# Reload schedule for the row-kept activations, program-order pins on side work on the tensor and scalar engines, and shifted deferral counts around retention and cross-attention

A Trainium2 kernel in Tile, reviewed for correctness before it was run.

## The reference

~~~python
import jax, jax.numpy as jnp
from jax import lax
import numpy as np
D_MODEL = 2048
BATCH = 1
SEQ = 256
DEPTH = 1
N_MEM = 256
RET_HEADS = 8
RET_QK_DIM = 128
RET_V_DIM = 256
D_RET_QK = RET_HEADS * RET_QK_DIM
D_RET_V = RET_HEADS * RET_V_DIM
RET_CHUNK = 128
RNN_WIDTH = D_MODEL
RNN_BLOCKS = 16
RNN_BLOCK = RNN_WIDTH // RNN_BLOCKS
RNN_CONV = 4
RG_C = 8.0
XA_HEADS = 4
XA_HEAD_DIM = D_MODEL // XA_HEADS
D_FF = 5632
FFN_CONV = 3
ROPE_BASE = 10000.0
NORM_EPS = 1e-6
GN_EPS = 1e-5
MAX_POS_OFFSET = 1024
kernel_name = "hybrid_retention_rglru_gated_merge"
def rmsnorm(x, w):
    xf = x.astype(jnp.float32)
    y = xf * lax.rsqrt(jnp.mean(xf * xf, axis=-1, keepdims=True) + NORM_EPS)
    return (y * w.astype(jnp.float32)).astype(x.dtype)
def rotary(x, positions):
    d = x.shape[-1]
    half = d // 2
    inv_freq = ROPE_BASE ** (-jnp.arange(0, half, dtype=jnp.float32) * 2.0 / d)
    ang = positions.astype(jnp.float32)[..., None] * inv_freq
    cos = jnp.cos(ang)[:, :, None, :].astype(x.dtype)
    sin = jnp.sin(ang)[:, :, None, :].astype(x.dtype)
    x1, x2 = x[..., :half], x[..., half:]
    return jnp.concatenate([x1 * cos - x2 * sin, x2 * cos + x1 * sin], axis=-1)
def causal_dwconv(x, w, bias):
    k, c = w.shape
    y = lax.conv_general_dilated(
        x, w[:, None, :].astype(x.dtype), window_strides=(1,), padding=((k - 1, 0),),
        dimension_numbers=("NWC", "WIO", "NWC"), feature_group_count=c)
    return y + bias.astype(x.dtype)
def chunkwise_retention(q, k, v):
    dtype = v.dtype
    q = q.astype(jnp.float32)
    k = k.astype(jnp.float32)
    v = v.astype(jnp.float32)
    b, s, h, dk = q.shape
    dv = v.shape[-1]
    n = RET_CHUNK
    c = s // n
    log_gamma = jnp.log1p(-(2.0 ** (-5.0 - jnp.arange(h, dtype=jnp.float32))))
    idx = jnp.arange(n, dtype=jnp.float32)
    rel = idx[:, None] - idx[None, :]
    causal = rel >= 0
    d_intra = jnp.where(causal[None], jnp.exp(log_gamma[:, None, None] * jnp.where(causal, rel, 0.0)[None]), 0.0)
    q_decay = jnp.exp(log_gamma[None, :] * (idx[:, None] + 1.0))
    k_decay = jnp.exp(log_gamma[None, :] * (n - 1.0 - idx[:, None]))
    chunk_decay = jnp.exp(log_gamma * n)
    qc = q.reshape(b, c, n, h, dk)
    kc = k.reshape(b, c, n, h, dk)
    vc = v.reshape(b, c, n, h, dv)
    scores = jnp.einsum("bcnhd,bcmhd->bchnm", qc, kc) * d_intra
    inner = jnp.einsum("bchnm,bcmhe->bcnhe", scores, vc)
    kv = jnp.einsum("bcmhd,bcmhe->bchde", kc * k_decay[None, None, :, :, None], vc)
    def step(state, kv_c):
        return state * chunk_decay[None, :, None, None] + kv_c, state
    init = jnp.zeros((b, h, dk, dv), jnp.float32)
    _, prev = lax.scan(step, init, jnp.moveaxis(kv, 1, 0))
    prev = jnp.moveaxis(prev, 0, 1)
    cross = jnp.einsum("bcnhd,bchde->bcnhe", qc * q_decay[None, None, :, :, None], prev)
    return (inner + cross).reshape(b, s, h, dv).astype(dtype)
def head_groupnorm(x, w):
    xf = x.astype(jnp.float32)
    mu = jnp.mean(xf, axis=-1, keepdims=True)
    xc = xf - mu
    var = jnp.mean(xc * xc, axis=-1, keepdims=True)
    y = xc * lax.rsqrt(var + GN_EPS) * w.astype(jnp.float32).reshape(x.shape[2], x.shape[3])
    return y.astype(x.dtype)
def rg_lru(xr, w_a, b_a, w_x, b_x, lam):
    b, s, w = xr.shape
    xb = xr.reshape(b, s, RNN_BLOCKS, RNN_BLOCK)
    gate_r = jax.nn.sigmoid(jnp.einsum("bsgi,gij->bsgj", xb, w_a).reshape(b, s, w) + b_a)
    gate_i = jax.nn.sigmoid(jnp.einsum("bsgi,gij->bsgj", xb, w_x).reshape(b, s, w) + b_x)
    log_a = -RG_C * gate_r.astype(jnp.float32) * jax.nn.softplus(-lam.astype(jnp.float32))
    a = jnp.exp(log_a)
    u = jnp.sqrt(-jnp.expm1(2.0 * log_a)) * (gate_i * xr).astype(jnp.float32)
    def combine(left, right):
        a_l, b_l = left
        a_r, b_r = right
        return a_l * a_r, a_r * b_l + b_r
    _, hseq = lax.associative_scan(combine, (a, u), axis=1)
    return hseq.astype(xr.dtype)
def memory_cross_attention(hn, mem_n, w_q, w_k, w_v, w_o):
    b, s, _ = hn.shape
    m = mem_n.shape[1]
    q = (hn @ w_q).reshape(b, s, XA_HEADS, XA_HEAD_DIM)
    k = (mem_n @ w_k).reshape(b, m, XA_HEADS, XA_HEAD_DIM)
    v = (mem_n @ w_v).reshape(b, m, XA_HEADS, XA_HEAD_DIM)
    logits = jnp.einsum("bshd,bmhd->bhsm", q, k).astype(jnp.float32) * (XA_HEAD_DIM ** -0.5)
    p = jax.nn.softmax(logits, axis=-1).astype(v.dtype)
    o = jnp.einsum("bhsm,bmhd->bshd", p, v).reshape(b, s, D_MODEL)
    return o @ w_o
def conv_gated_ffn(hn, w_up, conv_w, conv_b, w_down):
    up = causal_dwconv(hn @ w_up, conv_w, conv_b)
    gate, val = jnp.split(up, 2, axis=-1)
    return (jax.nn.silu(gate) * val) @ w_down
def setup_inputs(seed: int = 0) -> dict:
    key = jax.random.key(seed)
    ks = jax.random.split(key, 32)
    f32 = jnp.float32
    d_in = 2 * D_RET_QK + 2 * D_RET_V + 2 * RNN_WIDTH + 2 * D_MODEL
    def dense(k, shape, fan_in, scale=1.0):
        return jax.random.normal(k, shape, f32) * (scale * fan_in ** -0.5)
    def gain(k, shape):
        return 1.0 + 0.02 * jax.random.normal(k, shape, f32)
    def bias(k, shape):
        return 0.01 * jax.random.normal(k, shape, f32)
    u = jax.random.uniform(ks[10], (DEPTH, RNN_WIDTH), f32, 0.9, 0.999)
    start = jax.random.randint(ks[2], (BATCH, 1), 0, MAX_POS_OFFSET, dtype=jnp.int32)
    return {
        "x": jax.random.normal(ks[0], (BATCH, SEQ, D_MODEL), f32),
        "mem": jax.random.normal(ks[1], (BATCH, N_MEM, D_MODEL), f32),
        "positions": start + jnp.arange(SEQ, dtype=jnp.int32)[None, :],
        "norm_mix_w": gain(ks[3], (DEPTH, D_MODEL)),
        "w_in": dense(ks[4], (DEPTH, D_MODEL, d_in), D_MODEL),
        "ret_gn_w": gain(ks[5], (DEPTH, D_RET_V)),
        "rnn_conv_w": dense(ks[6], (DEPTH, RNN_CONV, RNN_WIDTH), RNN_CONV),
        "rnn_conv_b": bias(ks[7], (DEPTH, RNN_WIDTH)),
        "rg_w_a": dense(ks[8], (DEPTH, RNN_BLOCKS, RNN_BLOCK, RNN_BLOCK), RNN_BLOCK),
        "rg_b_a": bias(ks[9], (DEPTH, RNN_WIDTH)),
        "rg_w_x": dense(ks[11], (DEPTH, RNN_BLOCKS, RNN_BLOCK, RNN_BLOCK), RNN_BLOCK),
        "rg_b_x": bias(ks[12], (DEPTH, RNN_WIDTH)),
        "rg_lambda": jnp.log(u) - jnp.log1p(-u),
        "w_proj_ret": dense(ks[13], (DEPTH, D_RET_V, D_MODEL), D_RET_V),
        "w_proj_rnn": dense(ks[14], (DEPTH, RNN_WIDTH, D_MODEL), RNN_WIDTH),
        "w_mix_out": dense(ks[15], (DEPTH, D_MODEL, D_MODEL), D_MODEL, 0.5),
        "norm_xa_w": gain(ks[16], (DEPTH, D_MODEL)),
        "norm_mem_w": gain(ks[17], (DEPTH, D_MODEL)),
        "xa_w_q": dense(ks[18], (DEPTH, D_MODEL, D_MODEL), D_MODEL),
        "xa_w_k": dense(ks[19], (DEPTH, D_MODEL, D_MODEL), D_MODEL),
        "xa_w_v": dense(ks[20], (DEPTH, D_MODEL, D_MODEL), D_MODEL),
        "xa_w_o": dense(ks[21], (DEPTH, D_MODEL, D_MODEL), D_MODEL, 0.5),
        "norm_ffn_w": gain(ks[22], (DEPTH, D_MODEL)),
        "ffn_w_up": dense(ks[23], (DEPTH, D_MODEL, 2 * D_FF), D_MODEL),
        "ffn_conv_w": dense(ks[24], (DEPTH, FFN_CONV, 2 * D_FF), FFN_CONV),
        "ffn_conv_b": bias(ks[25], (DEPTH, 2 * D_FF)),
        "ffn_w_down": dense(ks[26], (DEPTH, D_FF, D_MODEL), D_FF, 0.5),
        "final_norm_w": gain(ks[27], (D_MODEL,)),
    }
def reference(x, mem, positions, norm_mix_w, w_in, ret_gn_w, rnn_conv_w, rnn_conv_b,
              rg_w_a, rg_b_a, rg_w_x, rg_b_x, rg_lambda, w_proj_ret, w_proj_rnn, w_mix_out,
              norm_xa_w, norm_mem_w, xa_w_q, xa_w_k, xa_w_v, xa_w_o,
              norm_ffn_w, ffn_w_up, ffn_conv_w, ffn_conv_b, ffn_w_down, final_norm_w):
    b, s, _ = x.shape
    sizes = [D_RET_QK, D_RET_QK, D_RET_V, D_RET_V, RNN_WIDTH, RNN_WIDTH, D_MODEL, D_MODEL]
    offsets = [int(o) for o in np.cumsum(sizes)[:-1]]
    h = x
    for l in range(DEPTH):
        hn = rmsnorm(h, norm_mix_w[l])
        q, k, v, g_ret, xr, yr, g_a, g_b = jnp.split(hn @ w_in[l], offsets, axis=-1)
        q = rotary(q.reshape(b, s, RET_HEADS, RET_QK_DIM), positions)
        k = rotary(k.reshape(b, s, RET_HEADS, RET_QK_DIM), positions) * (RET_QK_DIM ** -0.5)
        v = v.reshape(b, s, RET_HEADS, RET_V_DIM)
        ret = head_groupnorm(chunkwise_retention(q, k, v), ret_gn_w[l]).reshape(b, s, D_RET_V)
        ret_out = jax.nn.silu(g_ret) * ret
        xr = causal_dwconv(xr, rnn_conv_w[l], rnn_conv_b[l])
        hr = rg_lru(xr, rg_w_a[l], rg_b_a[l], rg_w_x[l], rg_b_x[l], rg_lambda[l])
        rnn_out = jax.nn.gelu(yr) * hr
        merged = (jax.nn.sigmoid(g_a) * (ret_out @ w_proj_ret[l])
                  + jax.nn.sigmoid(g_b) * (rnn_out @ w_proj_rnn[l]))
        h = h + merged @ w_mix_out[l]
        hn = rmsnorm(h, norm_xa_w[l])
        mem_n = rmsnorm(mem, norm_mem_w[l])
        h = h + memory_cross_attention(hn, mem_n, xa_w_q[l], xa_w_k[l], xa_w_v[l], xa_w_o[l])
        hn = rmsnorm(h, norm_ffn_w[l])
        h = h + conv_gated_ffn(hn, ffn_w_up[l], ffn_conv_w[l], ffn_conv_b[l], ffn_w_down[l])
    return rmsnorm(h, final_norm_w)
_drawn_inputs = setup_inputs
def setup_inputs(seed=0):
    import zlib
    import numpy as np
    out = dict(_drawn_inputs(seed))
    spreads = {}
    factors = {'norm_mix_w': 7.754,
     'ret_gn_w': 8.0,
     'rnn_conv_b': 8.0,
     'rg_b_a': 39.434,
     'rg_b_x': 29.796,
     'norm_xa_w': 8.0,
     'norm_mem_w': 8.0,
     'norm_ffn_w': 20.173,
     'ffn_conv_b': 40.672,
     'final_norm_w': 7.972}
    for name, (base, spread) in spreads.items():
        noise = np.random.default_rng([zlib.crc32(name.encode()), seed]).standard_normal(out[name].shape)
        drawn = base * np.exp(spread * noise) if base else spread * noise
        out[name] = __import__('jax').numpy.asarray(drawn.astype(out[name].dtype))
    for name, factor in factors.items():
        out[name] = (out[name] * factor).astype(out[name].dtype)
    return out
~~~

## The kernel before

This version passed the check below.

Parts that the change does not touch are left out, as marked.

~~~python
from contextlib import ExitStack
import numpy as np
import concourse.bass as bass
import concourse.tile as tile
from concourse import mybir
from concourse._compat import with_exitstack
F32 = mybir.dt.float32
F32R = mybir.dt.float32r
I32 = mybir.dt.int32
U16 = mybir.dt.uint16
AF = mybir.ActivationFunctionType
ALU = mybir.AluOpType
AX = mybir.AxisListType
P = 128
D = 2048
S = 256
NT = D // P
HEADS = 8
DK = 128
DV = 256
XH = 4
XD = D // XH
FF = 5632
NF = FF // P
BW = 512
KC = 4
KH = 2
RAW_BUFS = 6
PART_BUFS = 3
AHEAD = 2
WARM = 8
URGENT = 5
EPS = 1e-6
GN_EPS = 1e-5
FF_PARTS = [4, 4, 3]
O_Q, O_K, O_V, O_G = 0, 1024, 2048, 4096
O_XR, O_YR, O_GA, O_GB = 6144, 8192, 10240, 12288
C_ID, C_INVF, C_SIGN, C_DEC = 0, 128, 129, 130
C_WIDTH = 130 + HEADS * S
# ... lines 40 to 84 left out
RESIDUAL = {"w_mix_out": ((0, 1), (2,), (3,)), "xa_w_v": ((0, 1), (2,), (3,)), "xa_w_o": ((0, 1), (2, 3))}
PAIR_UNITS = [
# ... lines 87 to 141 left out
):
    nc = tc.nc
    act, dve, pe, pool, sp = nc.scalar, nc.vector, nc.tensor, nc.gpsimd, nc.sync
    cp = ctx.enter_context(tc.tile_pool(name="cp", bufs=1))
    wp = ctx.enter_context(tc.tile_pool(name="wp", bufs=2))
    bp = ctx.enter_context(tc.tile_pool(name="bp", bufs=24))
    tp = ctx.enter_context(tc.tile_pool(name="tp", bufs=10))
    sp_ = ctx.enter_context(tc.tile_pool(name="sp", bufs=2))
    pm = ctx.enter_context(tc.tile_pool(name="pm", bufs=3, space=bass.MemoryType.PSUM))
    px = ctx.enter_context(tc.tile_pool(name="px", bufs=2, space=bass.MemoryType.PSUM))
    dp = ctx.enter_context(tc.tile_pool(name="dp", bufs=1, space=bass.MemoryType.DRAM))
# ... lines 153 to 156 left out
    def big(shape, dt=F32, s="b"):
        return bp.tile(shape, dt, tag="big", name=nm(s))
    def tmp(s="t"):
        return tp.tile([P, 2, S], F32, tag="tmp", name=nm(s))
    def acc():
        return pm.tile([P, 2, BW], F32, tag="acc", name=nm("acc"))
    def small(shape=(P, 2, S)):
        return px.tile(list(shape), F32, tag="sm", name=nm("sm"))
    def load_rows(src, c, cs=slice(0, BW), t=None):
        if t is None:
            t = big([P, 2, BW], s="nat")
# ... lines 168 to 171 left out
    pa = cp.tile([P, P], F32, name="pa")
    pb = cp.tile([P, 80], F32, name="pb")
    pf = cp.tile([P, 4, NF2], F32, name="pf")
    act.dma_start(out=pa[:, 0:16], in_=by_feature[:, 0:16])
    cid = cp.tile([P, C_DEC], F32, name="cid")
# ... lines 177 to 179 left out
    ones = cp.tile([P, P], F32, name="ones")
    dve.memset(ones, 1.0)
    mhalf = cp.tile([P, 8], F32, name="mhalf")
    dve.memset(mhalf, -0.5)
    early = sp_.tile([P, 1], F32, tag="pt3", bufs=2, name="early")
    act.activation(early, ones[:, 0:1], AF.Identity, scale=ones[:, 1:2])
    warm = px.tile([P, 2, S], F32, tag="sm", name="warm")
# ... lines 187 to 201 left out
    def prefetch(n):
        while len(ahead) < n and taken[0] < len(stream):
# ... lines 204 to 207 left out
            if op == "new":
                raw = wp.tile([P, KC, BW], F32, tag="raw", bufs=RAW_BUFS, name=nm("raw"))
# ... lines 210 to 231 left out
            hi = wp.tile([P, KC, BW], F32R, tag="hi", bufs=PART_BUFS, name=nm("hi"))
            lo = wp.tile([P, KC, BW], F32R, tag="lo", bufs=PART_BUFS, name=nm("lo"))
# ... lines 234 to 322 left out
    def pair_products(w, row, st, ss, c0, c1, out):
# ... lines 324 to 340 left out
        for kind, parts in units(*e):
            if kind in rows:
                k0, *to = rows[kind]
                ops = [
                    [halves(st[(k0 + k) // 2], k % 2, slice(tt * P, (tt + 1) * P)) for k in range(KC)]
                    for tt in range(2)
                ]
                run(to, ops, parts)
            else:
                o, t, j, tt = where[kind]
                if t == "a":
                    ops = [halves(st[k], j, slice(tt * P, (tt + 1) * P)) for k in range(KC)]
                else:
                    ops = [(ss[k][:, 0, j * P : (j + 1) * P], ss[k][:, 1, j * P : (j + 1) * P]) for k in range(KC)]
                run(((o, names[kind]),), (ops,), parts)
# ... lines 356 to 374 left out
    def pair_out(w, st, ss, c0, r=None):
        o0, o1 = (big([P, 2, BW], s="o") for _ in range(2))
        if r is not None:
            neg = sp_.tile([P, 2], F32, tag="neg", name=nm("neg"))
            dve.tensor_scalar_mul(neg, r, -1.0)
        def copy(o, i, tt):
            if r is None:
                act.copy(o, i)
            else:
                act.mul(o, i, r[:, tt : tt + 1])
        def add(o, i):
            if r is None:
                dve.tensor_tensor(out=o, in0=o, in1=i, op=ALU.add)
            else:
                for tt in range(2):
                    dve.scalar_tensor_tensor(
# ... lines 391 to 393 left out
        def less(o, i, tt):
            if r is None:
                dve.tensor_tensor(out=o, in0=o, in1=i, op=ALU.subtract)
            else:
                dve.scalar_tensor_tensor(
                    out=o, in0=i, scalar=neg[:, tt : tt + 1], in1=o, op0=ALU.mult, op1=ALU.add
                )
        def out(kind, x, z, yu, rw):
            if kind == "q1":
                copy(o0[:, 0, :], x, 0)
            elif kind == "q5":
                for tt in range(2):
                    copy(o1[:, tt, :], z, tt)
                later(3, lambda: add(o1, rw))
            elif kind == "q6":
                less(o1[:, 0, :], x, 0)
            elif kind == "q7":
                copy(o0[:, 1, :], x, 1)
                less(o1[:, 1, :], x, 1)
            elif kind == "p3":
                add(o0, yu)
        pair_products(w, 0, st, ss, c0, c0 + BW, out)
        return o0, o1
    def sums(src, scale=None):
        t = big([P, 2, BW], F32R, s="ss")
        m = tmp("sm")
        f = m.rearrange("p a n -> p (a n)")
# ... lines 421 to 423 left out
        dve.tensor_tensor(out=s2, in0=s1, in1=a11, op=ALU.subtract)
        dve.tensor_tensor(out=s3, in0=a11, in1=a21, op=ALU.subtract)
        dve.tensor_tensor(out=s4, in0=a12, in1=s2, op=ALU.add)
        if scale is None:
            act.copy(t[:, 0, :], f)
            dve.tensor_tensor(out=t[:, 1, :], in0=f, in1=t[:, 0, :].bitcast(F32), op=ALU.subtract)
        else:
            act.mul(t[:, 0, :], f, scale)
            dve.scalar_tensor_tensor(
                out=t[:, 1, :], in0=f, scalar=scale, in1=t[:, 0, :].bitcast(F32), op0=ALU.mult, op1=ALU.subtract
            )
        return t
    def product(o, l, r, start, stop):
        for i, (a, b) in enumerate(((l[0], r[0]), (l[0], r[1]), (l[1], r[0]))):
            pe.matmul(o, a, b, start=start and i == 0, stop=stop and i == 2, skip_group_check=True)
    def halves(t, j, cs=slice(0, S)):
        return t[:, j, cs], t[:, j, S + cs.start : S + cs.stop]
    def transposed(rows):
        for k in range(0, rows.shape[2], 2 * P):
            t = small()
            for j in range(2):
                for tt in range(2):
                    pe.transpose(
                        t[:, j, tt * P : (tt + 1) * P], rows[:, tt, k + j * P : k + (j + 1) * P], ident
                    )
            yield t
    def joined(a, s="j"):
        c = tmp("c")
        o = tmp(s)
        with tc.high_priority(URGENT):
            act.copy(c, a[:, :, S:BW])
            dve.tensor_tensor(out=o, in0=a[:, :, 0:S], in1=c, op=ALU.add)
        return o
    def split_pair(src, scale=None):
        t = big([P, 2, BW], F32R, s="s")
        if scale is None:
            act.copy(t[:, :, 0:S], src)
            dve.tensor_tensor(out=t[:, :, S:BW], in0=src, in1=t[:, :, 0:S].bitcast(F32), op=ALU.subtract)
        else:
            act.mul(t[:, :, 0:S], src, scale)
            dve.scalar_tensor_tensor(
# ... lines 465 to 468 left out
    def split_rows(a, r):
        hi, lo = (big([P, 2, BW], F32R, s="v") for _ in range(2))
        for tt in range(2):
            c = r[:, tt : tt + 1]
# ... lines 473 to 477 left out
        return hi, lo
    def split_cols(src, wcol):
        t = big([P, 2, BW], F32R, s="s")
        for j in range(2):
            act.activation(t[:, j, 0:S], src[:, j, :], AF.Identity, scale=wcol(j))
            dve.scalar_tensor_tensor(
                out=t[:, j, S:BW], in0=src[:, j, :], scalar=wcol(j), in1=t[:, j, 0:S].bitcast(F32),
                op0=ALU.mult, op1=ALU.subtract,
            )
        return t
    half_rs0 = cp.tile([P, 2], F32, name="half_rs0")
# ... lines 489 to 494 left out
    def spread_tokens(r):
        diag = tmp("diag")
        bc = small((P, S))
        for tt in range(2):
            dve.tensor_scalar_mul(diag[:, 0, tt * P : (tt + 1) * P], ident, r[:, tt : tt + 1])
            pe.matmul(
                bc[:, tt * P : (tt + 1) * P], ones, diag[:, 0, tt * P : (tt + 1) * P], start=True, stop=True
            )
        act.copy(rsb, bc)
    def rsqrt_small(ap, n, scale, eps):
        v = sp_.tile([P, n], F32, tag="rv", bufs=4, name=nm("rv"))
        dve.tensor_scalar(out=v, in0=ap, scalar1=scale, scalar2=eps, op0=ALU.mult, op1=ALU.add)
        o = sp_.tile([P, n], F32, tag="ro", bufs=5, name=nm("ro"))
        pool.tensor_tensor(out=o, in0=v, in1=mhalf[:, 0:n], op=ALU.pow)
        return o
    class Pairs(list):
        def __init__(self, src, wcol, summed=False):
            self.src, self.wcol, self.raw = src, wcol, []
            self.summed, self.sums = summed, []
        def load(self, n):
            while len(self.raw) < n:
                k2 = len(self.raw)
                t = tmp("xt")
                src = self.src[:, 2 * k2 : 2 * k2 + 2, :]
                if k2 == 0 and self is xs:
                    sp.dma_start(out=t[:, 0, :], in_=src[:, 0, :])
                    self.rest = (t[:, 1, :], src[:, 1, :])
                else:
                    sp.dma_start(out=t, in_=src)
                self.raw.append(t)
        def __getitem__(self, i):
            while len(self) <= i:
                k2 = len(self)
                self.load(min(NT // 2, k2 + 2))
                t = self.raw[k2]
                if self.summed and k2 < KC:
                    for j in range(2):
                        act.activation(t[:, j, :], t[:, j, :], AF.Identity, scale=self.wcol(2 * k2 + j))
                    self.append(split_pair(t))
                    self.sums.append(sums(t))
                else:
                    self.append(split_cols(t, lambda j: self.wcol(2 * k2 + j)))
            return list.__getitem__(self, i)
    xs = Pairs(x_t, p_mix)
    qjoin = [joined(t, "q") for t in gemm_t("w_in", 0, xs, NT, O_Q)]
    posi = big([P, S], I32, s="posi")
    sp.dma_start(out=posi, in_=positions[0].partition_broadcast(P))
    def rms(rows, pin=False):
        ss = sp_.tile([P, 2, 4], F32, tag="ss0", name=nm("ss"))
        for c in range(4):
            for tt in range(2):
                junk = tp.tile([P, BW], F32, tag="tmp", name=nm("junk"))
                i = act.activation(junk, rows[c][:, tt, :], AF.Square, accum_out=ss[:, tt, c : c + 1])
                if pin:
                    tc.keep_in_program_order(i)
        var = sp_.tile([P, 2], F32, tag="var", name=nm("var"))
        dve.tensor_reduce(out=var, in_=ss, axis=AX.X, op=ALU.add)
        return rsqrt_small(var, 2, 1.0 / D, EPS)
    rs0 = rms(xin, pin=True)
    dve.tensor_scalar_mul(half_rs0, rs0, 0.5)
    rsb = cp.tile([P, S], F32, name="rsb")
# ... lines 556 to 562 left out
    cos = cp.tile([P, S], F32, name="cos")
    sin = cp.tile([P, S], F32, name="sin")
    TWO_PI = 2.0 * np.pi
# ... lines 566 to 568 left out
    MAGIC = 12582912.0
# ... lines 570 to 587 left out
    def rotated(qs_):
        o = []
        cb = cos[:, None, :].to_broadcast([P, 2, S])
        for pr in range(2):
# ... lines 592 to 599 left out
            dve.tensor_add(ta, ta, tb)
            o.append(split_pair(ta))
        return o
    class Kept(list):
        def __init__(self, name, scale=None, summed=True):
            self.rows = dp.tile([NT // 2, P, 2, S], F32, name=name)
            self.scale, self.stored, self.sums, self.summed = scale, 0, [], summed
        def store(self, t):
            sp.dma_start(out=self.rows[self.stored], in_=t)
            self.stored += 1
        def __getitem__(self, i):
            while len(self) <= i:
                assert len(self) < self.stored
                t = tmp("kt")
                sp.dma_start(out=t, in_=self.rows[len(self)])
                self.append(split_pair(t, self.scale))
                if self.summed and len(self) <= KC:
                    self.sums.append(sums(t, self.scale))
            return list.__getitem__(self, i)
    def words(t):
        return t.bitcast(U16).rearrange("p t (w two) -> p t w two", two=2)
    def planes(t, rows, cs=slice(0, BW)):
        for i in range(2):
            act.copy(t[:, :, i, cs], words(rows)[:, :, :, 1 - i])
    def join_planes(d, pr):
        t = tmp("jp")
        for i in range(2):
            act.copy(words(t)[:, :, :, 1 - i], d[:, i, 2 * pr : 2 * pr + 2, :])
        return t
    class KeptRows(list):
        def __init__(self, name, wcol=None):
            self.rows = dp.tile([4, S, 2 * BW], U16, name=name)
            self.wcol, self.sums, self.turned = wcol, [], None
        def store(self, b, t):
            sp.dma_start(
                out=self.rows[b].rearrange("(t p) c -> p t c", p=P), in_=t.rearrange("p t a w -> p t (a w)")
            )
        def __getitem__(self, i):
            while len(self) <= i:
                k = len(self)
                if k % 2 == 0:
                    self.turned = big([P, 2, KC, S], U16, s="d")
                    sp.dma_start_transpose(
                        out=self.turned.rearrange("p a c s -> p (a c) s"), in_=self.rows[k // 2]
                    )
                t = join_planes(self.turned, k % 2)
                if self.wcol is not None:
                    for j in range(2):
                        act.activation(t[:, j, :], t[:, j, :], AF.Identity, scale=self.wcol(2 * k + j))
                self.append(split_pair(t))
                if self.wcol is not None and len(self) <= KC:
                    self.sums.append(sums(t))
            return list.__getitem__(self, i)
    ret = KeptRows("ret", lambda i: half_gn[:, i : i + 1])
    head_rows = [None]
    def finish_head(g, hh, raw):
        if hh % 2 == 0:
            head_rows[0] = big([P, 2, 2, BW], U16, s="hr")
        planes(head_rows[0], raw, slice((hh % 2) * DV, (hh % 2 + 1) * DV))
        if hh % 2 == 1:
            ret.store(2 * g + hh // 2, head_rows[0])
    def retain(g, qr, kr, vs, dec, gates):
        stats = sp_.tile([P, 8, 2], F32, tag="mv", name=nm("mv"))
        raws = []
        def scores(hh):
            sc = small((P, 384))
            k, q = kr[hh // 2], qr[hh // 2]
            product(sc[:, 0:S], halves(k, hh % 2, slice(0, P)), halves(q, hh % 2), True, True)
            late = slice(P, S)
            product(sc[:, S : S + P], halves(k, hh % 2, late), halves(q, hh % 2, late), True, True)
            pr_ = tp.tile([P, 384], F32, tag="tmp", name=nm("pret"))
            dve.tensor_tensor(out=pr_[:, 0:S], in0=sc[:, 0:S], in1=dec[:, hh, :], op=ALU.mult)
            dve.tensor_tensor(out=pr_[:, S:384], in0=sc[:, S:384], in1=dec[:, hh, 0:P], op=ALU.mult)
            phi, plo = (tp.tile([P, 384], F32R, tag="tmp", name=nm("ps")) for _ in range(2))
            act.copy(phi, pr_)
            dve.tensor_tensor(out=plo, in0=pr_, in1=phi.bitcast(F32), op=ALU.subtract)
            later(0, lambda: values(hh, phi, plo))
        def values(hh, phi, plo):
            vc = slice((hh % 2) * DV, (hh % 2 + 1) * DV)
            v0, v1 = ([t[:, tt, vc] for t in vs[hh // 2]] for tt in range(2))
            p0, p1, p2 = ([t[:, c * P : (c + 1) * P] for t in (phi, plo)] for c in range(3))
            ro = small()
            product(ro[:, 0, :], p0, v0, True, True)
            product(ro[:, 1, :], p1, v0, True, False)
            product(ro[:, 1, :], p2, v1, False, True)
            bn = sp_.tile([P, 2, 6], F32, tag="bn", name=nm("bn"))
            rc = tmp("rc")
            act.copy(rc, ro)
            for tt in range(2):
                dve.bn_stats(out=bn[:, tt, :], in_=rc[:, tt, :])
                dve.bn_aggr(out=stats[:, 2 * hh + tt, :], in_=bn[:, tt, :])
            raws.append(rc)
            if hh == 3:
                later(1, rsqrt)
        def rsqrt():
            rstd = rsqrt_small(stats[:, :, 1], 8, 1.0, GN_EPS).rearrange("p (h t) -> p h t", t=2)
            later(1, lambda: normalise(rstd))
        def normalise(rstd):
            for tt in range(2):
                dve.tensor_scalar_mul(rstd[:, :, tt], rstd[:, :, tt], rs0[:, tt : tt + 1])
            for hh in range(4):
                for tt in range(2):
                    y = raws[hh][:, tt, :]
                    dve.scalar_tensor_tensor(
                        out=y, in0=y, scalar=stats[:, 2 * hh + tt, 0:1],
                        in1=gates[hh // 2][:, tt, (hh % 2) * DV : (hh % 2 + 1) * DV],
                        op0=ALU.subtract, op1=ALU.mult,
                    )
                    act.mul(y, y, rstd[:, hh, tt : tt + 1])
                later(1 + hh // 2, lambda hh=hh: finish_head(g, hh, raws[hh]))
        for hh in range(4):
            later(hh if hh < 3 else 5, lambda hh=hh: scores(hh))
    xs_sums = []
    def sum_x(i):
        t = tmp("xt")
        sp.dma_start(out=t, in_=x_t[:, 2 * i : 2 * i + 2, :])
        for j in range(2):
            act.activation(t[:, j, :], t[:, j, :], AF.Identity, scale=p_mix(2 * i + j))
        xs_sums.append(sums(t))
    def head_gate(a, t):
        for tt in range(2):
# ... lines 721 to 723 left out
    for g in range(2):
        dec = big([P, 4, S], s="dec")
        vs, turned = [], []
        for b, o in enumerate((O_Q, O_K)):
            a = qjoin if g == b == 0 else [joined(t, "q") for t in gemm_t("w_in", 0, xs, NT, o + g * BW)]
            if b == 0:
                sp.dma_start(
                    out=dec,
                    in_=consts[:, C_DEC + g * 4 * S : C_DEC + (g + 1) * 4 * S].rearrange("p (h s) -> p h s", s=S),
                )
            if g > 0:
                turned.append(rotated(a))
                if b == 0:
                    vs += [split_rows(v, rs0) for v in pair_out("w_in", xs, xs_sums, O_V + 1024)]
            else:
                if b == 1:
                    turned.append(rotated(a))
                    for i in range(KC):
                        later(i, lambda i=i: sum_x(i))
                v = gemm_n("w_in", 0, xs, NT, O_V + b * BW)
                if b == 0:
                    turned.append(rotated(a))
                vs.append(split_rows(v, rs0))
        qr, kr = turned
        gates = [head_gate(a, big([P, 2, BW], s="gate")) for a in pair_out("w_in", xs, xs_sums, O_G + g * 1024)]
        retain(g, qr, kr, vs, dec, gates)
    lam = pb[:, 0:16]
    def sm16(s):
        return cp.tile([P, 16], F32, name=s)
    lt = tmp("lt")
    l_abs, l_z, l_s, l_s2, l_p = (lt[:, 0, 16 * i : 16 * i + 16] for i in range(5))
    dve.scalar_tensor_tensor(out=l_abs, in0=lam, scalar=-1.0, in1=lam, op0=ALU.mult, op1=ALU.max)
    act.activation(l_z, l_abs, AF.Exp, scale=-1.0)
    dve.tensor_scalar_add(l_s, l_z, 2.0)
    dve.reciprocal(l_s, l_s)
# ... lines 759 to 772 left out
    K0 = float(np.sqrt(2.0 / np.pi))
    rnn = Kept("rnn", 0.5, False)
    def recur(b, rgw, xr, gl):
        aa, tt_, ti = big([P, 4, S], s="aa"), big([P, 4, S], s="tt"), big([P, 4, S], s="ti")
        def gates(j):
            t = 4 * b + j
            c1 = slice(t, t + 1)
            gp = small()
            for i in range(2):
                pe.matmul(gp[:, i, :], rgw[:, i, j, :], xr[:, j, :], start=True, stop=True)
            tr = tp.tile([P, S], F32, tag="tr", bufs=2, name=nm("tr"))
            act.activation(tr, gp[:, 0, :], AF.Tanh, scale=0.5, bias=half_ba[:, c1])
# ... lines 785 to 787 left out
        def weigh():
            for pr in range(2):
                cs = slice(2 * pr, 2 * pr + 2)
                a2 = tmp("a2")
                dve.tensor_tensor(out=a2, in0=aa[:, cs, :], in1=aa[:, cs, :], op=ALU.mult)
                dve.scalar_tensor_tensor(
                    out=tt_[:, cs, :], in0=a2, scalar=1.0, in1=tt_[:, cs, :], op0=ALU.add, op1=ALU.mult
                )
            act.activation(tt_, tt_, AF.Sqrt, scale=0.25)
# ... lines 797 to 799 left out
        def scan():
# ... lines 801 to 804 left out
            for pr in range(2):
                o = tmp("rn")
                cs = slice(2 * pr, 2 * pr + 2)
                dve.tensor_tensor(out=o, in0=xr[:, cs, :], in1=gl[:, cs, :], op=ALU.mult)
                rnn.store(o)
        for j in range(4):
            later(j // 2, lambda j=j: gates(j))
        for n, fn in zip((2, 3, 4) if b < 3 else (6, 11, 17), (weigh, drive, scan)):
            later(n, fn)
    def recurrent(b):
        rgw = big([P, 2, 4, P], s="rgw")
        for i, src in enumerate((rg_w_a, rg_w_x)):
            sp.dma_start(out=rgw[:, i], in_=src[0, 4 * b : 4 * b + 4].rearrange("g i j -> i g j"))
        xr = big([P, 4, S], s="xr")
        for pr, a in enumerate(gemm_t("w_in", 0, xs, NT, O_XR + b * BW)):
            z = scaled(a, "xz")
            for j in range(2):
# ... lines 822 to 824 left out
                for s in range(1, 4):
# ... lines 826 to 828 left out
                    )
        gl = big([P, 4, S], s="gl")
        for pr, a in enumerate(gemm_t("w_in", 0, xs, NT, O_YR + b * BW)):
            y = scaled(a, "yz")
            y2, th = tmp("y2"), tmp("yt")
# ... lines 834 to 842 left out
    def turn_merged(m, pr):
        for t in transposed(m[:, :, pr * S : (pr + 1) * S]):
            if len(merged) < KC:
                c = tmp("mt")
                act.mul(c, t, 0.5)
                merged.append(split_pair(c))
                merged_sums.append(sums(c))
            else:
                merged.append(split_pair(t, 0.5))
    for b in range(4):
        recurrent(b)
    sig = []
    def gate(t, a):
        for tt in range(2):
            act.activation(t[:, tt, :], a[:, tt, :], AF.Tanh, scale=half_rs0[:, tt : tt + 1])
        sig.append(t)
    for c, b in ((O_GA, 0), (O_GA, 2), (O_GB, 0)):
        for t in pair_out("w_in", xs, xs_sums, c + b * BW):
            gate(t, t)
    for b in (2, 3):
        for i in range(2 * b - 2):
            later(i, lambda i=(i if b == 2 else i + 2): ret[i])
        gate(big([P, 2, BW], s="sig"), gemm_n("w_in", 0, xs, NT, O_GB + b * BW))
    for i in range(6, 8):
        later(i - 6, lambda i=i: ret[i])
    def gated(t, z):
        dve.scalar_tensor_tensor(out=t, in0=t, scalar=1.0, in1=z, op0=ALU.add, op1=ALU.mult)
    for b in (0, 2):
        if b == 2:
            for i in range(KC):
                later(7 + i, lambda i=i: rnn[i])
        for i, z in enumerate(pair_out("w_proj_ret", ret, ret.sums, b * BW)):
            gated(sig[b + i], z)
    for b in range(4):
        m = sig[4 + b]
        gated(m, gemm_n("w_proj_rnn", 0, rnn, NT, b * BW))
        dve.tensor_add(m, m, sig[b])
        for pr in range(2):
            later(pr, lambda m=m, pr=pr: turn_merged(m, pr))
    hrow = [load_rows(x, c) for c in range(2)]
    ms = Pairs(mem_t, p_mem, True)
    def residual(w, st, ssum, out, osum, wcol, steps=None):
        ss = sp_.tile([P, 2, 4], F32, tag="ss0", name=nm("ss"))
        for bs in RESIDUAL[w]:
            if steps:
                steps(bs[0])
            if len(bs) > 1:
                pair_add(w, 0, st, ssum, bs[0] * BW, bs[1] * BW, hrow[bs[0]], hrow[bs[1]])
            else:
                h = hrow[bs[0]]
                dve.tensor_add(h, h, gemm_n(w, 0, st, NT, bs[0] * BW))
            for i, b in enumerate(bs):
                squares(hrow[b], ss, b)
                for pr in range(2):
                    later(i if bs[0] and len(bs) > 1 else 2 * i + pr, lambda b=b, pr=pr: turn(b, pr, out, osum, wcol))
        return ss
    def turn(b, pr, out, osum, wcol):
        with tc.high_priority(URGENT):
            turn_rows(hrow[b][:, :, pr * S : (pr + 1) * S], 4 * b + 2 * pr, out, osum, wcol)
    def turn_rows(rows, i, out, osum, wcol):
        for t in transposed(rows):
            if osum is not None and len(out) < KC:
                c = tmp("tc")
                for j in range(2):
                    act.activation(c[:, j, :], t[:, j, :], AF.Identity, scale=wcol(i + j))
                out.append(split_pair(c))
                osum.append(sums(c))
            else:
                out.append(split_cols(t, lambda j: wcol(i + j)))
    def squares(y, ss, i):
        for tt in range(2):
            square(y[:, tt, :], ss[:, tt, i : i + 1])
    def square(y, o):
        junk = tp.tile([P, BW], F32, tag="tmp", name=nm("junk"))
        act.activation(junk[:, 0 : y.shape[1]], y, AF.Square, accum_out=o)
    def rstd_rows(ss):
        var = sp_.tile([P, 2], F32, tag="var", name=nm("var"))
# ... lines 920 to 922 left out
    ssm = sp_.tile([P, 2, 4], F32, tag="ss0", name="ssm")
# ... lines 924 to 935 left out
    hkept = dp.tile([4, P, 2, BW], F32, name="hkept")
    for b in range(4):
        sp.dma_start(out=hkept[b], in_=hrow[b])
    lscale = sp_.tile([P, 2], F32, tag="ls", name="lscale")
    dve.tensor_scalar_mul(lscale, rstd_rows(ss1), float(XD**-0.5))
    pTs, done = [], [0]
    def softmax(q, k):
        lg = small()
        for tt in range(2):
            for i in range(4):
                product(
                    lg[:, tt, :], halves(q[i // 2], i % 2, slice(tt * P, (tt + 1) * P)),
                    halves(k[i // 2], i % 2), i == 0, i == 3,
                )
        mx, nb, sm, rsm = (sp_.tile([P, 2], F32, tag=f"sx{i}", name=nm("sx")) for i in range(4))
        dve.tensor_reduce(out=mx, in_=lg, axis=AX.X, op=ALU.max)
        dve.scalar_tensor_tensor(out=nb, in0=mx, scalar=-1.0, in1=lscale, op0=ALU.mult, op1=ALU.mult)
        pr_ = tmp("prob")
        for tt in range(2):
            c1 = slice(tt, tt + 1)
            act.activation(
                pr_[:, tt, :], lg[:, tt, :], AF.Exp, scale=lscale[:, c1], bias=nb[:, c1], accum_out=sm[:, c1]
            )
        dve.reciprocal(rsm, sm)
        for tt in range(2):
            dve.tensor_scalar_mul(pr_[:, tt, :], pr_[:, tt, :], rsm[:, tt : tt + 1])
        later(1, lambda: transpose_probs(pr_))
    def transpose_probs(pr_):
        t = small()
        for kt in range(2):
            for tt in range(2):
                pe.transpose(t[:, kt, tt * P : (tt + 1) * P], pr_[:, tt, kt * P : (kt + 1) * P], ident)
        if done[0] == len(pTs):
            two = big([P, 2, BW], s="pT")
            pTs.extend(two[:, i, :].rearrange("p (k s) -> p k s", s=S) for i in range(2))
        pT = pTs[done[0]]
        done[0] += 1
        act.copy(pT, t)
    qs = KeptRows("qs")
    def row_planes(o):
        t = big([P, 2, 2, BW], U16, s="rp")
        planes(t, o)
        return t
    for b in (0, 2):
        for i in range(KC):
            if b == 0 and i < 2:
                later(5 + 4 * i, lambda i=i: ms[i])
            elif b == 2:
                later(2 * i, lambda i=i: ms[i])
                later(9 + i // 2, lambda i=i: ms[KC + i])
        for i, o in enumerate(pair_out("xa_w_q", h1s, h1s_sums, b * BW)):
            later(1 + 2 * i, lambda b=b + i, o=o: qs.store(b, row_planes(o)))
    def turn_key(b, o):
        rows = row_planes(o)
        d = big([P, 2, KC, S], U16, s="d")
        for tt in range(2):
            sp.dma_start_transpose(
                out=d.rearrange("p a c s -> p (a c) s")[:, :, tt * P : (tt + 1) * P],
                in_=rows[:, tt].rearrange("p a w -> p (a w)"),
            )
        ks = []
        for pr in range(2):
            later(2 + pr, lambda pr=pr: ks.append(split_pair(join_planes(d, pr))))
        later(4, lambda: softmax([qs[2 * b], qs[2 * b + 1]], ks))
    for b in (0, 2):
        for i in range(KC):
            later(4 + 2 * i, lambda i=i: qs[2 * b + i])
        for i, o in enumerate(pair_out("xa_w_k", ms, ms.sums, b * BW, rsms[0])):
            later(1 + 2 * i, lambda b=b + i, o=o: turn_key(b, o))
    osp, osp_sums = [], []
    def attend(b, v):
        phi, plo = (tp.tile([P, 2, S], F32R, tag="tmp", name=nm("ps")) for _ in range(2))
        act.copy(phi, pTs[b])
        dve.tensor_tensor(out=plo, in0=pTs[b], in1=phi.bitcast(F32), op=ALU.subtract)
        for pr in range(2):
            o = small()
            for j in range(2):
                cs = slice((2 * pr + j) * P, (2 * pr + j + 1) * P)
                for kt in range(2):
                    product(
                        o[:, j, :], [t[:, kt, cs] for t in v], (phi[:, kt, :], plo[:, kt, :]), kt == 0, kt == 1
                    )
            oc = tmp("oc")
            act.copy(oc, o)
            osp.append(split_pair(oc))
            if len(osp_sums) < KC:
                osp_sums.append(sums(oc))
    for i, o in enumerate(pair_out("xa_w_v", ms, ms.sums, 0)):
        later(1 + 3 * i, lambda b=i, o=o: attend(b, split_rows(o, rsms[0])))
    hrow = [big([P, 2, BW], s="nat") for _ in range(4)]
    for i in range(4):
        sp.dma_start(out=hrow[i], in_=hkept[i])
    for b in (2, 3):
        v = split_rows(gemm_n("xa_w_v", 0, ms, NT, b * BW), rsms[0])
# ... lines 1030 to 1046 left out
    def down(b0, hid, b, final):
        n = len(hid) * 2
        h = hrow[b]
        if not final or b < 3:
# ... lines 1051 to 1057 left out
        for tt in range(2):
            for c in range(2):
                cs = slice(c * S, (c + 1) * S)
                for k in range(n):
                    hi, lo = (t[:, k % KH, cs] for t in parts[k // KH])
                    h_, l_ = halves(hid[k // 2], k % 2, slice(tt * P, (tt + 1) * P))
                    product(accs[c][:, tt, 0:S], (h_, l_), (hi, lo), k == 0, k == n - 1)
                y = h[:, tt, cs]
                dve.tensor_add(y, y, accs[c][:, tt, 0:S])
                junk = tp.tile([P, S], F32, tag="tr", bufs=2, name=nm("junk"))
# ... lines 1068 to 1071 left out
            part = sp_.tile([P, 1], F32, tag="pt3", bufs=2, name=nm("pt3"))
# ... lines 1073 to 1075 left out
            for c in (1, 0, 3, 2):
# ... lines 1077 to 1081 left out
                elif c == 1:
                    dve.tensor_scalar_mul(y, y, r)
                else:
                    act.mul(y, y, r)
                queue = act if c == 2 else sp
                queue.dma_start(out=out[0, tt * P : (tt + 1) * P, c * BW : (c + 1) * BW], in_=y)
    ss3 = sp_.tile([P, 2, 5], F32, tag="ss3", bufs=1, name="ss3")
# ... lines 1089 to 1093 left out
    fkept = dp.tile([2, 4, P, 2, BW], F32, name="fkept")
    def put_rows(n, bs):
        for b in bs:
            sp.dma_start(out=fkept[n, b], in_=hrow[b])
    def get_rows(n, bs):
        for b in bs:
            hrow[b] = big([P, 2, BW], s="nat")
            sp.dma_start(out=hrow[b], in_=fkept[n, b])
    def hidden(gt, vl, pr, summed):
        cs = slice(2 * pr, 2 * pr + 2)
        th, o = tmp("ft"), tmp("fo")
        act.activation(th, gt[:, cs, :], AF.Tanh, scale=0.5)
        dve.scalar_tensor_tensor(out=o, in0=th, scalar=1.0, in1=gt[:, cs, :], op0=ALU.add, op1=ALU.mult)
        dve.tensor_tensor(out=o, in0=o, in1=vl[:, cs, :], op=ALU.mult)
        hid.append(split_pair(o, 0.5))
        if summed and len(hid_sums) < KC:
            hid_sums.append(sums(o, 0.5))
    put_rows(0, range(4))
# ... lines 1112 to 1149 left out
_INS = [
    "x", "mem", "positions", "rg_w_a", "rg_w_x", "final_norm_w",
]
_BY_FEATURE = [
# ... lines 1154 to 1156 left out
def kernel(**inputs):
# ... lines 1158 to 1169 left out
    for name, a in given.items():
        arrays[f"in_{name}"] = a
        args.append(
            nc.dram_tensor(f"in_{name}", a.shape, mybir.dt.from_np(a.dtype), kind="ExternalInput").ap()
        )
    args.append(nc.dram_tensor("out_0", (1, S, D), F32, kind="ExternalOutput").ap())
# ... lines 1176 to 1180 left out
~~~

## The change

The change separates fetching a kept block (`KeptRows.load`, a transposing DMA from DRAM) from joining it into split tiles (`__getitem__`), so the DMA can be issued several units before its data is needed. The first tensor-engine instruction of each retention, softmax, attention and transposing side job, and the first scalar-engine copy of each join, is pinned with `tc.keep_in_program_order` so that the scheduler does not hoist it into the weight stream. Deferral counts for retention values, key turning, softmax and the `x` sums are moved so that each job's inputs are ready when its slot in the stream arrives. The arithmetic is meant to stay the same.

~~~diff
--- before.py
+++ after.py
@@ -432,21 +432,25 @@
             dve.scalar_tensor_tensor(
                 out=t[:, 1, :], in0=f, scalar=scale, in1=t[:, 0, :].bitcast(F32), op0=ALU.mult, op1=ALU.subtract
             )
         return t
-    def product(o, l, r, start, stop):
+    def product(o, l, r, start, stop, behind=False):
         for i, (a, b) in enumerate(((l[0], r[0]), (l[0], r[1]), (l[1], r[0]))):
-            pe.matmul(o, a, b, start=start and i == 0, stop=stop and i == 2, skip_group_check=True)
+            ins = pe.matmul(o, a, b, start=start and i == 0, stop=stop and i == 2, skip_group_check=True)
+            if behind and i == 0:
+                tc.keep_in_program_order(ins)
     def halves(t, j, cs=slice(0, S)):
         return t[:, j, cs], t[:, j, S + cs.start : S + cs.stop]
     def transposed(rows):
         for k in range(0, rows.shape[2], 2 * P):
             t = small()
             for j in range(2):
                 for tt in range(2):
-                    pe.transpose(
+                    ins = pe.transpose(
                         t[:, j, tt * P : (tt + 1) * P], rows[:, tt, k + j * P : k + (j + 1) * P], ident
                     )
+                    if k + j + tt == 0:
+                        tc.keep_in_program_order(ins)
             yield t
     def joined(a, s="j"):
         c = tmp("c")
         o = tmp(s)
@@ -623,27 +627,28 @@
             act.copy(t[:, :, i, cs], words(rows)[:, :, :, 1 - i])
     def join_planes(d, pr):
         t = tmp("jp")
         for i in range(2):
-            act.copy(words(t)[:, :, :, 1 - i], d[:, i, 2 * pr : 2 * pr + 2, :])
+            ins = act.copy(words(t)[:, :, :, 1 - i], d[:, i, 2 * pr : 2 * pr + 2, :])
+            if i == 0:
+                tc.keep_in_program_order(ins)
         return t
     class KeptRows(list):
         def __init__(self, name, wcol=None):
             self.rows = dp.tile([4, S, 2 * BW], U16, name=name)
-            self.wcol, self.sums, self.turned = wcol, [], None
+            self.wcol, self.sums, self.turned = wcol, [], []
         def store(self, b, t):
             sp.dma_start(
                 out=self.rows[b].rearrange("(t p) c -> p t c", p=P), in_=t.rearrange("p t a w -> p t (a w)")
             )
+        def load(self):
+            d = big([P, 2, KC, S], U16, s="d")
+            sp.dma_start_transpose(out=d.rearrange("p a c s -> p (a c) s"), in_=self.rows[len(self.turned)])
+            self.turned.append(d)
         def __getitem__(self, i):
             while len(self) <= i:
                 k = len(self)
-                if k % 2 == 0:
-                    self.turned = big([P, 2, KC, S], U16, s="d")
-                    sp.dma_start_transpose(
-                        out=self.turned.rearrange("p a c s -> p (a c) s"), in_=self.rows[k // 2]
-                    )
-                t = join_planes(self.turned, k % 2)
+                t = join_planes(self.turned[k // 2], k % 2)
                 if self.wcol is not None:
                     for j in range(2):
                         act.activation(t[:, j, :], t[:, j, :], AF.Identity, scale=self.wcol(2 * k + j))
                 self.append(split_pair(t))
@@ -663,24 +668,24 @@
         raws = []
         def scores(hh):
             sc = small((P, 384))
             k, q = kr[hh // 2], qr[hh // 2]
-            product(sc[:, 0:S], halves(k, hh % 2, slice(0, P)), halves(q, hh % 2), True, True)
+            product(sc[:, 0:S], halves(k, hh % 2, slice(0, P)), halves(q, hh % 2), True, True, True)
             late = slice(P, S)
             product(sc[:, S : S + P], halves(k, hh % 2, late), halves(q, hh % 2, late), True, True)
             pr_ = tp.tile([P, 384], F32, tag="tmp", name=nm("pret"))
             dve.tensor_tensor(out=pr_[:, 0:S], in0=sc[:, 0:S], in1=dec[:, hh, :], op=ALU.mult)
             dve.tensor_tensor(out=pr_[:, S:384], in0=sc[:, S:384], in1=dec[:, hh, 0:P], op=ALU.mult)
             phi, plo = (tp.tile([P, 384], F32R, tag="tmp", name=nm("ps")) for _ in range(2))
             act.copy(phi, pr_)
             dve.tensor_tensor(out=plo, in0=pr_, in1=phi.bitcast(F32), op=ALU.subtract)
-            later(0, lambda: values(hh, phi, plo))
+            later(1, lambda: values(hh, phi, plo))
         def values(hh, phi, plo):
             vc = slice((hh % 2) * DV, (hh % 2 + 1) * DV)
             v0, v1 = ([t[:, tt, vc] for t in vs[hh // 2]] for tt in range(2))
             p0, p1, p2 = ([t[:, c * P : (c + 1) * P] for t in (phi, plo)] for c in range(3))
             ro = small()
-            product(ro[:, 0, :], p0, v0, True, True)
+            product(ro[:, 0, :], p0, v0, True, True, True)
             product(ro[:, 1, :], p1, v0, True, False)
             product(ro[:, 1, :], p2, v1, False, True)
             bn = sp_.tile([P, 2, 6], F32, tag="bn", name=nm("bn"))
             rc = tmp("rc")
@@ -737,13 +742,13 @@
                     vs += [split_rows(v, rs0) for v in pair_out("w_in", xs, xs_sums, O_V + 1024)]
             else:
                 if b == 1:
                     turned.append(rotated(a))
-                    for i in range(KC):
-                        later(i, lambda i=i: sum_x(i))
                 v = gemm_n("w_in", 0, xs, NT, O_V + b * BW)
                 if b == 0:
                     turned.append(rotated(a))
+                    for i in range(KC):
+                        later(i, lambda i=i: sum_x(i))
                 vs.append(split_rows(v, rs0))
         qr, kr = turned
         gates = [head_gate(a, big([P, 2, BW], s="gate")) for a in pair_out("w_in", xs, xs_sums, O_G + g * 1024)]
         retain(g, qr, kr, vs, dec, gates)
@@ -855,17 +860,26 @@
     def gate(t, a):
         for tt in range(2):
             act.activation(t[:, tt, :], a[:, tt, :], AF.Tanh, scale=half_rs0[:, tt : tt + 1])
         sig.append(t)
+    def reload(kept, n, tiles):
+        later(n, kept.load)
+        for i, m in enumerate(tiles):
+            later(m, lambda i=len(kept.planned) + i: kept[i])
+        kept.planned += tiles
+    ret.planned = ()
     for c, b in ((O_GA, 0), (O_GA, 2), (O_GB, 0)):
+        if c == O_GB:
+            reload(ret, 5, (8, 9))
         for t in pair_out("w_in", xs, xs_sums, c + b * BW):
             gate(t, t)
     for b in (2, 3):
-        for i in range(2 * b - 2):
-            later(i, lambda i=(i if b == 2 else i + 2): ret[i])
+        reload(ret, 0, (2, 3))
+        if b == 3:
+            later(2, ret.load)
         gate(big([P, 2, BW], s="sig"), gemm_n("w_in", 0, xs, NT, O_GB + b * BW))
-    for i in range(6, 8):
-        later(i - 6, lambda i=i: ret[i])
+    for n in (0, 3):
+        later(n, lambda i=6 + n // 3: ret[i])
     def gated(t, z):
         dve.scalar_tensor_tensor(out=t, in0=t, scalar=1.0, in1=z, op0=ALU.add, op1=ALU.mult)
     for b in (0, 2):
         if b == 2:
@@ -944,9 +958,9 @@
         for tt in range(2):
             for i in range(4):
                 product(
                     lg[:, tt, :], halves(q[i // 2], i % 2, slice(tt * P, (tt + 1) * P)),
-                    halves(k[i // 2], i % 2), i == 0, i == 3,
+                    halves(k[i // 2], i % 2), i == 0, i == 3, tt + i == 0,
                 )
         mx, nb, sm, rsm = (sp_.tile([P, 2], F32, tag=f"sx{i}", name=nm("sx")) for i in range(4))
         dve.tensor_reduce(out=mx, in_=lg, axis=AX.X, op=ALU.max)
         dve.scalar_tensor_tensor(out=nb, in0=mx, scalar=-1.0, in1=lscale, op0=ALU.mult, op1=ALU.mult)
@@ -963,9 +977,11 @@
     def transpose_probs(pr_):
         t = small()
         for kt in range(2):
             for tt in range(2):
-                pe.transpose(t[:, kt, tt * P : (tt + 1) * P], pr_[:, tt, kt * P : (kt + 1) * P], ident)
+                ins = pe.transpose(t[:, kt, tt * P : (tt + 1) * P], pr_[:, tt, kt * P : (kt + 1) * P], ident)
+                if kt + tt == 0:
+                    tc.keep_in_program_order(ins)
         if done[0] == len(pTs):
             two = big([P, 2, BW], s="pT")
             pTs.extend(two[:, i, :].rearrange("p (k s) -> p k s", s=S) for i in range(2))
         pT = pTs[done[0]]
@@ -994,13 +1010,15 @@
                 in_=rows[:, tt].rearrange("p a w -> p (a w)"),
             )
         ks = []
         for pr in range(2):
-            later(2 + pr, lambda pr=pr: ks.append(split_pair(join_planes(d, pr))))
-        later(4, lambda: softmax([qs[2 * b], qs[2 * b + 1]], ks))
+            later(3 + pr, lambda pr=pr: ks.append(split_pair(join_planes(d, pr))))
+        later(5, lambda: softmax([qs[2 * b], qs[2 * b + 1]], ks))
     for b in (0, 2):
-        for i in range(KC):
-            later(4 + 2 * i, lambda i=i: qs[2 * b + i])
+        for i in range(2):
+            later(1 + 4 * i, qs.load)
+            for pr in range(2):
+                later(4 + 4 * i + 2 * pr, lambda i=2 * b + 2 * i + pr: qs[i])
         for i, o in enumerate(pair_out("xa_w_k", ms, ms.sums, b * BW, rsms[0])):
             later(1 + 2 * i, lambda b=b + i, o=o: turn_key(b, o))
     osp, osp_sums = [], []
     def attend(b, v):
@@ -1012,9 +1030,10 @@
             for j in range(2):
                 cs = slice((2 * pr + j) * P, (2 * pr + j + 1) * P)
                 for kt in range(2):
                     product(
-                        o[:, j, :], [t[:, kt, cs] for t in v], (phi[:, kt, :], plo[:, kt, :]), kt == 0, kt == 1
+                        o[:, j, :], [t[:, kt, cs] for t in v], (phi[:, kt, :], plo[:, kt, :]), kt == 0, kt == 1,
+                        pr + j + kt == 0,
                     )
             oc = tmp("oc")
             act.copy(oc, o)
             osp.append(split_pair(oc))
~~~

## The check

The check is the build for the chip, then a run in the instruction-level simulator with its race detector on. The run must end, and the outputs must be finite and agree with the reference within bounds. The ways it can end:

A. it passes
B. a data race: two accesses to the same memory (SBUF, PSUM or DRAM) that nothing orders, a PSUM bank conflict among them
C. a semaphore race: a wait that different increments can meet, or an increment or clear that is not ordered with a wait and can change what the wait sees
D. deadlock or hang: instructions wait on each other for ever, whether the build finds the cycle, the simulator stops, or the run times out
E. NaN or inf turns up in an output or on the way
F. wrong values: finite, but they differ from the reference by more than the check allows
G. a read of memory that was never written or still holds another tile's data, or an access out of bounds
H. the build refuses the kernel: no space, an operand or instruction that the hardware rules do not allow, or a check of the builder such as low-precision accumulation
I. the chip stops the program with an error

## The review, before the run

`later(n, f)` is read as "run f at a unit boundary n units on". A gemm of 16 k-tiles is taken as four units and a pair as about eleven. The bodies are not shown.

**Slots of tag `big` (24), the tightest resource.** `d` tiles now live from `load` to their second join. Tiles of one tag are first written in code order, so the build deadlocks only if program-order liveness exceeds 24.
- `O_GB` pair: `xs` 8, `xs_sums` 4, `sig` 4, `o0`/`o1` 2, `d` 1, and `ret[0]`, `ret[1]` with sums 4. That makes 23.
- `O_GB` b=2: `xs_sums` are dead. `xs` 8, `sig` 6, ret 4, `d` 1, then `ret[2]`, `ret[3]` with sums 4: at most 23.
- `O_GB` b=3: 8 + 7 + 8 + `d` = 24 at unit 0. By unit 2 at least four `xs` tiles have had their last read, so `ret[4]` and the fourth load bring it to 22.
- `w_proj_ret`: `sig` 8, ret 8, sums 4, outputs 2 = 22.
- `xa_w_k` b=2: `ms` with sums 12, `qs[0..4]` 5, two `ks`, one key `d`, two query `d`, outputs 2. That is exactly 24 just before `softmax`. `qs[5]` reads its `d` for the last time in `join_planes` before `split_pair` writes, so it stays at 24. `softmax` then frees four. If a nested `later` costs one unit more, the peak is again 24.
- Early `sum_x`: 17 during the K gemm of g=0. The gates peak of 24 is the same as before.
- g=1 start: 23, minus `kr[0]`, `qr[0]` and `vs[0]` (4), plus `dec` 1, rotated 2, `o0`/`o1` 2: 24.
- `recurrent(0)`: 23 + `rgw` = 24 at its start, as before.

**Slots of tag `tmp` (10).** `later(1, lambda: values(hh, phi, plo))` holds `phi`/`plo` longer. Overlapping scores hold at most 7. Around `rotated`, rows 2 to 3, `phi`/`plo` 2, `q` 2 and `ta`/`tb` give about 9. The four `rc` tiles die one unit later, still inside the V pair or `recurrent(1)`. No visible line uses `tmp` across units in `pair_out`.

**Loads against stores.** `load` reads `self.rows[len(self.turned)]`, so it must be traced after that row's store.
- `ret` rows are finished by the end of `recurrent(1)`, well before `O_GB`.
- `qs` rows 0 and 1 are stored at units 1 and 3 of the second `xa_w_q` pair and loaded in the first `xa_w_k` pair. Rows 2 and 3 are stored in the first `xa_w_k` pair and loaded in the second.
- The dependence through the DRAM tile is then tracked.

**Indices.** `i=len(kept.planned) + i` binds at definition, giving 0,1, then 2,3, then 4,5. `6 + n // 3` gives 6 and 7. The four `ret.load` calls precede every `turned[k // 2]`, including an on-demand `ret[7]` inside the pair. `qs` index `2 * b + 2 * i + pr` gives 0..3, then 4..7.

**Order of dependent jobs.** `turn_key` at 1 and 3, joins after 3 and 4, softmax after 5, probabilities after 1 more: all before `attend` reads `pTs[b]`. `xs_sums` is complete before the first gates pair.

**Pins.** Each pin only adds an order that program order already has. Program order fits the slots, so no cycle arises. The `high_priority` block in `turn` changes priority, not dependences. `tc.keep_in_program_order` is already used on an activation; here it also takes the results of `matmul`, `transpose` and `copy`.

**PSUM.** `start`/`stop` flags are unchanged. The Trainium skill's PSUM page says a starting matmul clears written-bits across its bank and quadrants. `lg` still finishes row half 0 before half 1 starts, and a pin cannot reverse that.

**Transposing DMAs.** All are issued from `sp`, so they form one stream. The Trainium skill's DMA page reports corruption only between different streams.

**Numerics and shapes.** Operands, dtypes and sum orders are the same.

Least trusted: the second `xa_w_k` pair, which has no spare `big` slot by this count.

A 80%, B 2%, C 1%, D 10%, E 1%, F 2%, G 2%, H 2%, I 0%

Forecast: A

## The result

The version passed the check. It also gave the right result on a Trainium2 chip.

## Why

The change moves work in time without altering the arithmetic, so it holds if each moved job still finds its input traced before it and its slot free.

**Fetch after store.** `load` takes `in_=self.rows[len(self.turned)]`, so a call placed before that row's store would read DRAM that was never written.
- For `qs`, `pair_out` returns before its jobs are registered, so a store runs in the stream that follows. Rows 0 and 1 are stored at units 1 and 3 of the second `xa_w_q` pair. Rows 2 and 3 are stored at the same units of the first `xa_w_k` pair.
- The loads `later(1 + 4 * i, qs.load)` are registered before each `xa_w_k` pair. Rows 0 and 1 are fetched in the first pair, rows 2 and 3 in the second. Issuing all four loads in the first pair could have put row 2 or 3 at risk, depending on the units chosen.
- For `ret`, the last head is finished about ten units after `retain`, by the deferral counts shown. Four calls of `recurrent` and two `O_GA` pairs lie before the first `reload`.

**Join after fetch.** `join_planes(self.turned[k // 2], k % 2)` would raise an index error during tracing if a join came first. The `O_GB` pair loads row 0 at 5 and joins at 8 and 9. The two later gemms load rows 1 and 2 at 0 and join at 2 and 3. Row 3 is loaded at 2 of the last gemm, and tiles 6 and 7 are joined after it. For `qs`, each `xa_w_k` pair loads two rows at 1 and 5 and joins them at 4, 6, 8 and 10; the two softmaxes that use them fall, by their counts, at 6 and 8 of the stream after that pair.

**Index binding.** `lambda i=len(kept.planned) + i: kept[i]` fixes its value when it is defined, before `kept.planned += tiles`. A lambda that read `kept.planned` when run would see a later total.

**Order-dependent lists.** `raws.append(rc)` is later read as `raws[hh]`, and `pTs[done[0]]` counts softmaxes. Both need their jobs to run in head order. The move to `later(1, lambda: values(hh, phi, plo))` shifts every head by the same amount, and the scores are registered at 0, 1, 2 and 5. `turn_key` shifts its joins and softmax alike. Delaying one head only could have swapped two heads, with finite but wrong output.

**Slots.** `turned` became a list that keeps every fetched tile. A Python reference does not hold a slot: `Pairs.raw` already kept eight `tmp` tiles for `xs` and more for `ms` with `bufs=10`, and the earlier version passed. A fetched `d` occupies one of the 24 `big` slots from its load to its second join. The passing build shows that no cycle over slots arose.

**Pins.** Each pin sits on the first write of a side job's tile, or on the first copy of a join. In the code shown, a tile of the two-slot `sm` tag is last read in the job that writes it, so at its program position the next first write waits, for its slot, on readers that come earlier in the code. That fits the absence of a lock on that tag. The transpose pin in `transposed` fires only for `k + j + tt == 0`, the first write of the first tile.

**PSUM.** `start` and `stop` are passed as before. The new argument touches only `ins`.

**Not settled.** The bodies of `later`, the gemms and most of `pair_products` are left out, so unit counts are inferred and the exact `big` and `tmp` peaks are unproven. Apart from the version before, which has none of them, no run with a single pin, shift or early load removed is shown. Whether any of them changes speed is not run here.

## On a chip

A simulator pass leaves open what real DMA timing does. Two transposing streams in flight together can silently corrupt each other, as the Trainium skill's DMA page states. In the code shown every `dma_start_transpose` is issued from `sp`, which makes one stream, and the result on the chip was also right. How many runs that covers is not shown.

## The review in hindsight

The forecast of A was right. The deciding step was "`load` reads `self.rows[len(self.turned)]`, so it must be traced after that row's store", followed by placing each `qs` store and load in its own pair, and then checking that loads precede every `turned[k // 2]`.

There is one real gap. Where `values` and the softmax were deferred further, the review checked how long tiles live and whether results arrive before `attend`. It did not state that the jobs still run in head order, on which `raws.append(rc)` and `pTs[done[0]]` depend. Adding the counts shows that order is kept.

The slot totals of exactly 24 rest on unit lengths the review declared as a reading. The pass shows that no deadlock arose, but it does not confirm the totals. The review also took it without argument that the new `turned` list holds no slots; `Pairs.raw` with `bufs=10` would have closed that point.

## What to carry to other kernels

When a fetch is split from its use and issued early, place three events on one timeline for every row: the store, the load and the first use. A load traced before its store reads unwritten or older data, and in this kernel a use traced before its load fails while tracing. When deferral counts change, check every list filled by append and read by index, because a shift that reorders the jobs puts their results under the wrong index. Count the longer-lived tiles against their tag's slots, by last access and not by Python references.
